# A change to a kernel

A Trainium2 kernel in raw Bass. Each change is traced through the code before it is run; then its result is given, and at the end why.

## The inputs

From the reference program:

~~~python
D_MODEL = 1024
BATCH = 1
SEQ = 256
DEPTH = 1
D_MIX = D_MODEL
GLA_HEADS = 4
GLA_HEAD_V = (D_MIX // 2) // GLA_HEADS
GLA_HEAD_K = GLA_HEAD_V // 2
GLA_GATE_RANK = 16
GLA_GATE_TAU = 16.0
GLA_CHUNK = 64
MOBA_HEADS = 4
MOBA_HEAD_DIM = (D_MIX - GLA_HEADS * GLA_HEAD_V) // MOBA_HEADS
MOBA_BLOCK = 256
MOBA_TOPK = 3
MOBA_QUERY_GROUP = 8
ROPE_THETA = 10000.0
D_FF = -(-8 * D_MODEL // (3 * 256)) * 256
EPS = 1e-6
GLA_QK = GLA_HEADS * GLA_HEAD_K
GLA_V = GLA_HEADS * GLA_HEAD_V
MOBA_W = MOBA_HEADS * MOBA_HEAD_DIM
IN_SIZES = (GLA_QK, GLA_QK, GLA_V, GLA_V, GLA_GATE_RANK, MOBA_W, MOBA_W, MOBA_W)
IN_OFFSETS = tuple(int(o) for o in np.cumsum((0,) + IN_SIZES))
D_IN_PROJ = IN_OFFSETS[-1]
kernel_name = "hymba_gla_moba_hybrid_block"
_drawn_inputs = setup_inputs
def setup_inputs(seed: int = 0) -> dict:
    key = jax.random.key(seed)
    ks = jax.random.split(key, 16)
    f32 = jnp.float32
    nrm = lambda k, shape, fan: jax.random.normal(k, shape, f32) * (fan ** -0.5)
    gain = lambda k, shape: 1.0 + 0.02 * jax.random.normal(k, shape, f32)
    x = jax.random.normal(ks[0], (BATCH, SEQ, D_MODEL), f32)
    offsets = jax.random.randint(ks[1], (BATCH, 1), 0, 1024, dtype=jnp.int32)
    positions = (offsets + jnp.arange(SEQ, dtype=jnp.int32)[None, :]).astype(jnp.int32)
    return {
        "x": x,
        "positions": positions,
        "norm1_gain": gain(ks[2], (DEPTH, D_MODEL)),
        "w_in": nrm(ks[3], (DEPTH, D_MODEL, D_IN_PROJ), D_MODEL),
        "w_gate_up": nrm(ks[4], (DEPTH, GLA_GATE_RANK, GLA_QK), GLA_GATE_RANK),
        "b_gate": 0.1 * jax.random.normal(ks[5], (DEPTH, GLA_QK), f32),
        "gla_out_gain": gain(ks[6], (DEPTH, GLA_HEAD_V)),
        "moba_out_gain": gain(ks[7], (DEPTH, MOBA_HEAD_DIM)),
        "w_out": nrm(ks[8], (DEPTH, D_MIX, D_MODEL), D_MIX),
        "norm2_gain": gain(ks[9], (DEPTH, D_MODEL)),
        "w_ffn_gate": nrm(ks[10], (DEPTH, D_MODEL, D_FF), D_MODEL),
        "w_ffn_up": nrm(ks[11], (DEPTH, D_MODEL, D_FF), D_MODEL),
        "w_ffn_down": nrm(ks[12], (DEPTH, D_FF, D_MODEL), D_FF),
        "final_norm_gain": gain(ks[13], (D_MODEL,)),
    }
def setup_inputs(seed=0):
    import zlib
    import numpy as np
    out = dict(_drawn_inputs(seed))
    spreads = {}
    factors = {'b_gate': 3.565,
     'gla_out_gain': 7.518,
     'moba_out_gain': 4.533,
     'norm2_gain': 4.757,
     'final_norm_gain': 2.75}
    for name, (base, spread) in spreads.items():
        noise = np.random.default_rng([zlib.crc32(name.encode()), seed]).standard_normal(out[name].shape)
        drawn = base * np.exp(spread * noise) if base else spread * noise
        out[name] = __import__('jax').numpy.asarray(drawn.astype(out[name].dtype))
    for name, factor in factors.items():
        out[name] = (out[name] * factor).astype(out[name].dtype)
    return out
~~~

## The kernel

This version passes the check below. Parts that the changes do not touch are left out, as marked.

~~~python
from contextlib import ExitStack
import numpy as np
import concourse.bass as bass
from concourse import mybir
P = 128
SEQ, D = 256, 1024
T = SEQ // P
KC = D // P
HEADS = 4
DV = 128
DK = 64
PAIRS = HEADS // 2
CHUNK = 64
CHUNKS = SEQ // CHUNK
RANK = 16
TAU = 16.0
QK = HEADS * DK
W = HEADS * DV
HALF = DV // 2
D_FF = 2816
EPS = 1e-6
ROPE_THETA = 10000.0
GQK, GV, GR, LOW, MQ, MK, MV = np.cumsum([0, 2 * QK, W, W, RANK, W, W]).tolist()
BLOCKS = (GQK, MQ, MK, MV, GV, GR)
FF = 256
PHASES = D_FF // FF
UNIT = 2048
RAW, RING = 3, 6
IN_UNITS, OUT_UNITS = 2 * len(BLOCKS), 4
PHASE0 = IN_UNITS + OUT_UNITS
UNITS = PHASE0 + 3 * PHASES
LOOPED = (PHASES - 3) // 2
LOW_COPIES = [P, KC, P // (2 * RANK), RANK]
SCALE = float(DV) ** -0.5
GATE_UP_BANKS = ((0, 3), (2, 3))
X2T_BANKS = (0, 3, 1, 2)
MASKED = -3.0e38
PI_BELOW = float(np.nextafter(np.float32(np.pi), np.float32(0)))
MAGIC = 1.5 * 2.0 ** 23
NORM1_ROW, NORM2_ROW, GLA_ROW, MOBA_ROW, GAIN_ROWS = 0, KC, 2 * KC, 2 * KC + 1, 2 * KC + 2
TWO_PI_BITS, TWO_PI_SCALE = 0x6487ED5110B4611A62633145C, 96
# ... lines 42 to 45 left out
        part = rest // grain * grain
# ... lines 47 to 49 left out
def phase_unit(j):
    return PHASE0 + 3 * j - (1 if j else 0)
def fill(u):
    return u // RAW + (1 if u % RAW else 0)
def build_block(nc, x, positions, norm1_gain, w_in, w_gate_up, b_gate, gla_out_gain, moba_out_gain,
                w_out, norm2_gain, w_ffn_gate, w_ffn_up, w_ffn_down, final_norm_gain, inv_freq, out):
    f32, f32r, i32 = mybir.dt.float32, mybir.dt.float32r, mybir.dt.int32
    ALU = mybir.AluOpType
    ACT = mybir.ActivationFunctionType
    AX = mybir.AxisListType
    with ExitStack() as ctx:
        def sb(name, shape, dt=f32):
            return ctx.enter_context(nc.sbuf_tensor(name, [P, *shape], dt))
        def sem(name):
            return ctx.enter_context(nc.semaphore(name))
        acc = ctx.enter_context(nc.psum_tensor("acc", [P, 4, 512], f32))
        aux = ctx.enter_context(nc.psum_tensor("aux", [P, 4, 512], f32))
        raw = sb("raw", [RAW, UNIT])
        w_hi = sb("w_hi", [RING, UNIT], f32r)
        w_lo = sb("w_lo", [RING, UNIT], f32r)
        x_sb = sb("x_sb", [T, D])
        aT_hi = sb("aT_hi", [KC, SEQ], f32r)
        aT_lo = sb("aT_lo", [KC, SEQ], f32r)
        pT_hi = sb("pT_hi", [2, SEQ], f32r)
        pT_lo = sb("pT_lo", [2, SEQ], f32r)
        ident = sb("ident", [P])
# ... lines 76 to 82 left out
        minus_half = sb("minus_half", [2 * HEADS])
# ... lines 84 to 89 left out
        cos_t = sb("cos_t", [T, HALF])
        sin_t = sb("sin_t", [T, HALF])
        ss = sb("ss", [2, T])
        ss_f = sb("ss_f", [T, 2])
        ms = sb("ms", [3, T])
        rstd = sb("rstd", [3, T])
        ss_h = sb("ss_h", [2, 2 * HEADS])
# ... lines 97 to 114 left out
        reuse_f = sb("reuse_f", [2048])
# ... lines 116 to 121 left out
        gain_f = reuse_a[:, :]
# ... lines 123 to 132 left out
        out_sb = reuse_e[:, :].rearrange("p (t n) -> p t n", t=T)
# ... lines 134 to 140 left out
        probT = reuse_f[:, 0:1536].rearrange("p (b h q) -> p b h q", b=3, h=HEADS)
        silu_r = reuse_f[:, 0:1024].rearrange("p (t h v) -> p t h v", t=T, h=HEADS)
        ang, turns, turns_lo, sin_arg = (reuse_e[:, n * T * HALF:(n + 1) * T * HALF] for n in range(4))
        x_loaded = [sem(f"x_loaded_{t}") for t in range(T)]
        rows_loaded = sem("rows_loaded")
        norm1_loaded = sem("norm1_loaded")
        low_loaded = sem("low_loaded")
        bias_loaded = sem("bias_loaded")
        first_loaded = [sem(f"first_loaded_{n}") for n in range(2)]
        up_loaded = sem("up_loaded")
        pos_loaded = sem("pos_loaded")
        gain_f_loaded = sem("gain_f_loaded")
        raw_loaded = [sem(f"raw_loaded_{s}") for s in range(RAW)]
        out_stored = sem("out_stored")
        consts_built = sem("consts_built")
        ident_built = sem("ident_built")
# ... lines 157 to 161 left out
        xT_in_psum = sem("xT_in_psum")
        xT_hi_ready = sem("xT_hi_ready")
        xT_lo_ready = sem("xT_lo_ready")
        first_hi_ready = sem("first_hi_ready")
        first_lo_ready = sem("first_lo_ready")
# ... lines 167 to 169 left out
        hi_ready = sem("hi_ready")
        lo_ready = sem("lo_ready")
        unit_used = sem("unit_used")
        ss_ready = sem("ss_ready")
        rstd_ready = sem("rstd_ready")
# ... lines 175 to 178 left out
        tile0_in_psum = sem("tile0_in_psum")
# ... lines 180 to 225 left out
        down_in_psum = sem("down_in_psum")
        x3_ready = sem("x3_ready")
        x3_sums_ready = sem("x3_sums_ready")
        gained = sem("gained")
        out_left_ready = sem("out_left_ready")
        out_right_ready = sem("out_right_ready")
        block = ctx.enter_context(nc.Block())
        @block.sync
        def _(sp):
            for t in range(T):
                sp.dma_start(x_sb[:, t, :], x[0, t * P:(t + 1) * P, :]).then_inc(x_loaded[t], 16)
            def load_unit(slot, parts):
                for dst, src in parts:
                    sp.dma_start(dst, src).then_inc(raw_loaded[slot], 16)
            def rows_unit(slot, w, row, n_rows, col, width):
                buf = raw[:, slot, :].rearrange("p (k n) -> p k n", k=n_rows)
# ... lines 242 to 250 left out
            def down_unit(slot, j):
                buf = raw[:, slot, :].rearrange("p (k n) -> p k n", k=2)
                load_unit(slot, [(buf[:, k, :], w_ffn_down[0, bass.ds(j * FF + k * P, P), :]) for k in range(2)])
            def raw_free(u):
                if isinstance(u, int) and u == RAW:
                    sp.wait_ge(first_lo_ready, 4)
                else:
                    sp.wait_ge(lo_ready, u - RAW)
            buf = raw[:, 0, :].rearrange("p (k n) -> p k n", k=4)
            for h in range(2):
                sp.dma_start(buf[:, 2 * h:2 * h + 2, :], w_in[0, 2 * h * P:2 * (h + 1) * P, BLOCKS[0]:BLOCKS[0] + 512]
                             .rearrange("(k p) n -> p k n", p=P)).then_inc(first_loaded[h], 16)
            sp.dma_start(low_raw[:, :, :], w_in[0, :, LOW:LOW + RANK].rearrange("(k p) n -> p k n", p=P)).then_inc(low_loaded, 16)
            for u in range(1, RAW):
                rows_unit(u, w_in[0], (u % 2) * 4 * P, 4, BLOCKS[u // 2], 512)
            for row, n_rows, src in ((NORM2_ROW, KC, norm2_gain.rearrange("l (k p) -> (l k) p", p=P)),
                                     (GLA_ROW, 1, gla_out_gain), (MOBA_ROW, 1, moba_out_gain)):
                sp.dma_start(other_rows[row - KC:row - KC + n_rows, :], src).then_inc(rows_loaded, 16)
            for n in range(2):
                sp.dma_start(w_up[n * RANK:(n + 1) * RANK, :], w_gate_up[0]).then_inc(up_loaded, 16)
# ... lines 271 to 293 left out
            raw_free(UNITS - 1)
            down_unit((UNITS - 1) % RAW, PHASES - 1)
            for t in range(T):
                halves = ((out_left_ready, slice(0, 512)), (out_right_ready, slice(512, D)))
                for ready, cols in (halves if t else halves[::-1]):
                    sp.wait_ge(ready, t + 1)
                    sp.dma_start(out[0, t * P:(t + 1) * P, cols], out_sb[:, t, cols]).then_inc(out_stored, 16)
            sp.wait_ge(out_stored, 16 * 2 * T)
        @block.gpsimd
        def _(pool):
            n_seq = [0]
            def then(ins):
                n_seq[0] += 1
                ins.then_inc(pool_seq, 1)
                pool.wait_ge(pool_seq, n_seq[0])
            with nc.allow_non_contiguous_dma(reason="256 positions, one per partition and tile"):
                pool.dma_start(pos_i[:, :], positions.rearrange("b (t p) -> p (b t)", p=P)).then_inc(pos_loaded, 16)
            pool.dma_start(freq[:, :], inv_freq.to_broadcast([P, HALF])).then_inc(pos_loaded, 16)
            then(nc.gpsimd.memset(ident[:, :], 0.0))
            nc.gpsimd.affine_select(out=ident[:, :], in_=ident[:, :], compare_op=ALU.not_equal, fill=1.0, base=0,
                                    pattern=[[-1, P]], channel_multiplier=1).then_inc(ident_built, 1)
            nc.gpsimd.memset(half_pi[:, :], float(np.pi / 2))
            nc.gpsimd.memset(one[:, :], 1.0)
            nc.gpsimd.memset(qdT[:, :, :, :], 0.0)
# ... lines 318 to 337 left out
            def wide_rstd(norm, t):
                pool.wait_ge(ss_ready, norm * T + t + 1)
                then(nc.gpsimd.tensor_scalar(ms[:, norm, t:t + 1], ss[:, norm, t:t + 1], 1.0 / D, EPS, ALU.mult, ALU.add))
                nc.gpsimd.tensor_tensor(rstd[:, norm, t:t + 1], ms[:, norm, t:t + 1], minus_half[:, 0:1],
                                        ALU.pow).then_inc(rstd_ready, 1)
# ... lines 343 to 349 left out
            for group in range(2):
                pool.wait_ge(ms_h_ready, group + 1)
                nc.gpsimd.tensor_tensor(rstd_h[:, group, :], ms_h[:, group, :], minus_half[:, :],
                                        ALU.pow).then_inc(rstd_h_ready, 1)
            for t in range(T):
                wide_rstd(1, t)
            for t in range(T):
                pool.wait_ge(x3_sums_ready, 2 * t + 1)
                then(nc.gpsimd.tensor_scalar(ms[:, 2, t:t + 1], ss_f[:, t, 0:1], 1.0 / D, EPS, ALU.mult, ALU.add))
                pool.wait_ge(x3_sums_ready, 2 * t + 2)
                then(nc.gpsimd.tensor_scalar(ss_f[:, t, 1:2], ss_f[:, t, 1:2], 1.0 / D, ms[:, 2, t:t + 1], ALU.mult, ALU.add))
                nc.gpsimd.tensor_tensor(rstd[:, 2, t:t + 1], ss_f[:, t, 1:2], minus_half[:, 0:1],
                                        ALU.pow).then_inc(rstd_ready, 1)
        @block.tensor
        def _(pe):
            def product(dst, k, t, right_hi, right_lo, first, last, left_hi=aT_hi, left_lo=aT_lo):
                tok = slice(t * P, (t + 1) * P)
                nc.tensor.matmul(dst, left_hi[:, k, tok], right_hi, start=first, stop=False)
                nc.tensor.matmul(dst, left_hi[:, k, tok], right_lo, start=False, stop=False)
                return nc.tensor.matmul(dst, left_lo[:, k, tok], right_hi, start=False, stop=last)
            def unit_ready(u):
                pe.wait_ge(hi_ready, u)
                pe.wait_ge(lo_ready, u)
            def weights(slot, width, k, lo=0, hi=None):
                hi = width if hi is None else hi
                return (w_hi[:, slot, k * width + lo:k * width + hi], w_lo[:, slot, k * width + lo:k * width + hi])
            pe.wait_ge(ident_built, 1)
            pe.wait_ge(norm1_loaded, 16)
            nc.tensor.transpose(acc[:, 3, NORM1_ROW:NORM1_ROW + KC], gain_rows[0:KC, :],
                                ident[0:KC, 0:KC]).then_inc(gains_in_psum, 1)
            def warm_up(n):
                for _ in range(n):
                    nc.tensor.transpose(acc[:, 2, 0:P], ident[:, :], ident[:, :])
            warm_up(4)
            for t in range(T):
                pe.wait_ge(x_loaded[t], 16)
                for bank in range(4):
                    for k in (2 * bank, 2 * bank + 1):
                        last = nc.tensor.transpose(aux[:, bank, (k % 2) * SEQ + t * P:(k % 2) * SEQ + (t + 1) * P],
                                                   x_sb[:, t, k * P:(k + 1) * P], ident[:, :])
                    if t == T - 1:
                        last.then_inc(xT_in_psum, 1)
            warm_up(8)
            def first_unit():
                for k in range(4):
                    pe.wait_ge(xT_hi_ready, k + 1)
                    pe.wait_ge(xT_lo_ready, k + 1)
                    pe.wait_ge(first_hi_ready, k + 1)
                    pe.wait_ge(first_lo_ready, k + 1)
                    for t in range(T):
                        last = product(acc[:, t, :], k, t, *weights(0, 512, k), k == 0, False)
                last.then_inc(unit_used, 1)
            def other_gains():
                pe.wait_ge(gains_ready, 1)
                pe.wait_ge(rows_loaded, 48)
                nc.tensor.transpose(acc[:, 3, 0:GAIN_ROWS - KC], other_rows[0:GAIN_ROWS - KC, :],
                                    ident[0:GAIN_ROWS - KC, 0:GAIN_ROWS - KC]).then_inc(gains_in_psum, 1)
# ... lines 407 to 416 left out
            def in_unit(u, midway=()):
                b, h = u // 2, u % 2
                unit_ready(u)
                if b == 1 and h == 0:
                    pe.wait_ge(lowT_ready, 1)
                    pe.wait_ge(gains_ready, 2)
                if b >= 2 and h == 0:
                    pe.wait_ge(block_ready, 2 * (b - 1))
                for t in range(T):
                    for k in range(4):
                        last = product(acc[:, 2 * (b % 2) + t, :], 4 * h + k, t, *weights(u % RING, 512, k),
                                       h == 0 and k == 0, h == 1 and k == 3)
                    if h == 1 and t == 0:
                        last.then_inc(tile0_in_psum, 1)
                    if t == 0:
                        for step in midway:
                            step()
                last.then_inc(unit_used, 1)
            def transposes(bank, blocks):
                for n, src in enumerate(blocks):
                    last = nc.tensor.transpose(aux[:, bank, n * P:(n + 1) * P], src, ident[:, :])
                return last
# ... lines 439 to 461 left out
            def moba_transposed(which):
                pe.wait_ge(rotated, which + 1)
                if which == 1:
                    pe.wait_ge(mT_by_act, 1)
                    pe.wait_ge(mT_by_dve, 1)
                for n, bank in enumerate((3, 0)):
                    transposes(bank, [m_rot[:, which, t, h, :] for h in (2 * n, 2 * n + 1)
                                      for t in range(T)]).then_inc(mT_in_psum, 1)
# ... lines 470 to 567 left out
                    pe.wait_ge(hiddenT_lo_ready, j - 1)
                transposes(1, [hidden[:, t, k * P:(k + 1) * P] for k in range(2)
                               for t in range(T)]).then_inc(hiddenT_in_psum, 1)
            def down(slot, j, tiles=range(T), first=False, last=False):
                pe.wait_ge(hiddenT_hi_ready, j)
                pe.wait_ge(hiddenT_lo_ready, j)
                hi, lo = (aT_hi, aT_lo) if last else (pT_hi, pT_lo)
                for t in tiles:
                    for n in range(2):
                        for k in range(2):
                            ins = product(acc[:, 2 * t + n, :], k, t, *weights(slot, D, k, 512 * n, 512 * n + 512),
                                          first and k == 0, last and k == 1, hi, lo)
                        if last:
                            ins.then_inc(down_in_psum, 1)
                if not last and tiles[-1] == T - 1:
                    ins.then_inc(unit_used, 1)
            def gate_up_phase(j, u, slot, parity):
                unit_ready(u)
                gate_up(slot % RING, 0, 0, parity)
                hidden_transposed(j)
                gate_up(slot % RING, 0, 1, parity)
                unit_ready(u + 1)
                for t in range(T):
                    gate_up((slot + 1) % RING, 1, t, parity)
            def ffn_phase(j, u, slot, parity, first=False):
                gate_up_phase(j, u, slot, parity)
                unit_ready(u + 2)
                down((slot + 2) % RING, j, first=first)
            midway = {3: [cumulate], 6: [lambda: moba_transposed(0)], 7: [lambda: moba_transposed(1)],
                      9: [probs_transposed], 10: [gla_updates], 11: [lambda: heads_transposed(0, (3, 0)), gla_outputs]}
            after = {0: [gate_low, other_gains], 1: [logits], 4: [gla_transposed], 6: [gla_scores],
                     7: [moba_scores], 9: [moba_outputs]}
            for u in range(IN_UNITS):
                if u == 0:
                    first_unit()
                else:
                    in_unit(u, midway.get(u, ()))
                for step in after.get(u, ()):
                    step()
            for t in range(T):
# ... lines 608 to 633 left out
                    ffn_phase(i * 2 + (2 + a), i * 6 + phase_unit(2 + a), phase_unit(2 + a), a)
            j, u = PHASES - 1, phase_unit(PHASES - 1)
            gate_up_phase(j, u, u, j % 2)
            unit_ready(u + 2)
            down((u + 2) % RING, j, tiles=(0,))
            hidden_transposed(PHASES)
            down((u + 2) % RING, j, tiles=(1,))
            unit_ready(UNITS - 1)
            down((UNITS - 1) % RING, PHASES, last=True)
        @block.scalar
        def _(act):
            n_seq = [0]
            def then(ins):
                n_seq[0] += 1
                ins.then_inc(act_seq, 1)
                act.wait_ge(act_seq, n_seq[0])
            act.dma_start(gain_rows[0:KC, :], norm1_gain.rearrange("l (k p) -> (l k) p", p=P)).then_inc(norm1_loaded, 16)
            nc.scalar.preload_act_table(ACT.Exp)
            def split_as(slot, fills, used=None):
                act.wait_ge(raw_loaded[slot % RAW], fills * 32)
                if used is not None:
                    act.wait_ge(unit_used, used)
                nc.scalar.copy(w_hi[:, slot % RING, :], raw[:, slot % RAW, :]).then_inc(hi_ready, 1)
            def split(u):
                split_as(u, fill(u), u - RING + 1 if u >= RING else None)
            def sum_squares(norm, t):
                nc.scalar.activation(reuse_f[:, t * D:(t + 1) * D], x_sb[:, t, :], ACT.Square,
                                     accum_out=ss[:, norm, t:t + 1]).then_inc(ss_ready, 1)
# ... lines 662 to 670 left out
            def take_xT(chunks):
                for k in chunks:
                    act.wait_ge(xT_in_psum, k // 2 + 1)
                    nc.scalar.mul(aT_hi[:, k, :], aux[:, k // 2, (k % 2) * SEQ:(k % 2 + 1) * SEQ],
                                  gains[:, NORM1_ROW + k:NORM1_ROW + k + 1]).then_inc(xT_hi_ready, 1)
            def split_first(half):
                act.wait_ge(first_loaded[half], 16)
                for k in (2 * half, 2 * half + 1):
                    nc.scalar.copy(w_hi[:, 0, k * 512:(k + 1) * 512], raw[:, 0, k * 512:(k + 1) * 512]).then_inc(first_hi_ready, 1)
            act.wait_ge(gains_ready, 1)
            take_xT((0, 1))
            split_first(0)
            take_xT((2, 3))
            split_first(1)
            take_xT((4, 5, 6, 7))
            act.wait_ge(low_loaded, 16)
            nc.scalar.copy(low_w[:, :, :, 0, :], low_raw[:, :, :].unsqueeze(2).to_broadcast(LOW_COPIES)).then_inc(low_hi_ready, 1)
            split(1)
            for t in range(T):
                act.wait_ge(x_loaded[t], 16)
                sum_squares(0, t)
            split(2)
            split(3)
            take_block(0, gqk)
            act.wait_ge(logits_ready, 1)
# ... lines 696 to 798 left out
            def take_hiddenT(dst):
                nc.scalar.copy(dst, aux[:, 1, :].rearrange("p (k s) -> p k s", k=2)).then_inc(hiddenT_hi_ready, 1)
            def ffn_phase(j, u, fills, slot, parity, n_units=3):
                act.wait_ge(hiddenT_in_psum, j)
                act.wait_ge(unit_used, u)
                take_hiddenT(pT_hi[:, :, :])
                for n in range(n_units):
                    split_as(slot + 3 + n, fills - (0 if (slot + n) % RAW else 1), u + (n + 4 - RING))
                take_gate(j, u, parity)
            ffn_phase(1, phase_unit(1), fill(phase_unit(2) + 1), phase_unit(1), 1)
            with act.Fori(0, LOOPED) as i:
# ... lines 810 to 812 left out
            ffn_phase(PHASES - 1, phase_unit(PHASES - 1), fill(phase_unit(PHASES) + 1), phase_unit(PHASES - 1),
                      (PHASES - 1) % 2, n_units=1)
            act.wait_ge(hiddenT_in_psum, PHASES)
            take_hiddenT(aT_hi[:, 0:2, :])
            def x3_squares(n):
                t, cols = n // 2, slice((n % 2) * 512, (n % 2 + 1) * 512)
                act.wait_ge(x3_ready, n + 1)
                nc.scalar.activation(reuse_f[:, n * 512:(n + 1) * 512], x_sb[:, t, cols], ACT.Square,
                                     accum_out=ss_f[:, t, n % 2:n % 2 + 1]).then_inc(x3_sums_ready, 1)
            def out_right(t):
                act.wait_ge(rstd_ready, 2 * T + t + 1)
                act.wait_ge(gained, 2 * t + 2)
                nc.scalar.mul(out_sb[:, t, 512:D], out_sb[:, t, 512:D], rstd[:, 2, t:t + 1]).then_inc(out_right_ready, 1)
            for n in range(3):
                x3_squares(n)
            out_right(0)
            x3_squares(3)
            out_right(1)
        @block.vector
        def _(dve):
            n_seq = [0]
            def then(ins):
                n_seq[0] += 1
                ins.then_inc(dve_seq, 1)
                dve.wait_ge(dve_seq, n_seq[0])
            def split(u, slot=None):
                slot = u if slot is None else slot
                dve.wait_ge(hi_ready, u)
                nc.vector.tensor_tensor(w_lo[:, slot % RING, :], raw[:, slot % RAW, :],
                                        w_hi[:, slot % RING, :].bitcast(f32), ALU.subtract).then_inc(lo_ready, 1)
            def lo_of_scaled(out_lo, src, gain, hi):
                return nc.vector.scalar_tensor_tensor(out=out_lo, in0=src, scalar=gain, in1=hi.bitcast(f32),
                                                      op0=ALU.mult, op1=ALU.subtract)
            def take_xT(chunks):
                for k in chunks:
                    dve.wait_ge(xT_hi_ready, k // 2 * 2 + 2)
                    lo_of_scaled(aT_lo[:, k, :], aux[:, k // 2, (k % 2) * SEQ:(k % 2 + 1) * SEQ],
                                 gains[:, NORM1_ROW + k:NORM1_ROW + k + 1], aT_hi[:, k, :]).then_inc(xT_lo_ready, 1)
            def split_first(k):
                dve.wait_ge(first_hi_ready, k + 1)
                cols = slice(k * 512, (k + 1) * 512)
                nc.vector.tensor_tensor(w_lo[:, 0, cols], raw[:, 0, cols], w_hi[:, 0, cols].bitcast(f32),
                                        ALU.subtract).then_inc(first_lo_ready, 1)
            dve.wait_ge(gains_in_psum, 1)
            nc.vector.tensor_copy(gains[:, 0:KC], acc[:, 3, 0:KC]).then_inc(gains_ready, 1)
            dve.wait_ge(gains_ready, 1)
            for k in range(4):
                take_xT((k,))
                split_first(k)
            take_xT((4, 5, 6, 7))
            split(1)
            dve.wait_ge(low_in_psum, 1)
            nc.vector.tensor_copy(lowT[0:2 * RANK, :], acc[0:2 * RANK, 2, 0:SEQ]).then_inc(lowT_ready, 1)
            dve.wait_ge(gains_in_psum, 2)
            nc.vector.tensor_copy(gains[:, KC:GAIN_ROWS], acc[:, 3, 0:GAIN_ROWS - KC]).then_inc(gains_ready, 1)
            split(2)
            split(3)
# ... lines 870 to 1008 left out
            def residual(t, n, ready):
                cols = slice(512 * n, 512 * n + 512)
                nc.vector.tensor_tensor(x_sb[:, t, cols], acc[:, 2 * t + n, :], x_sb[:, t, cols], ALU.add).then_inc(ready, 1)
# ... lines 1012 to 1035 left out
            def take_hiddenT(j, hi, lo):
                dve.wait_ge(hiddenT_hi_ready, j)
                nc.vector.tensor_tensor(lo, aux[:, 1, :].rearrange("p (k s) -> p k s", k=2), hi.bitcast(f32),
                                        ALU.subtract).then_inc(hiddenT_lo_ready, 1)
            def ffn_phase(j, u, slot, parity, n_units=3):
                take_hiddenT(j, pT_hi[:, :, :], pT_lo[:, :, :])
                for n in range(n_units):
                    split(u + 3 + n, slot + 3 + n)
                take_up(j, parity)
# ... lines 1045 to 1049 left out
            ffn_phase(PHASES - 1, phase_unit(PHASES - 1), phase_unit(PHASES - 1), (PHASES - 1) % 2, n_units=1)
            take_hiddenT(PHASES, aT_hi[:, 0:2, :], aT_lo[:, 0:2, :])
            def x3_part(n):
                dve.wait_ge(down_in_psum, n + 1)
                residual(n // 2, n % 2, x3_ready)
            def gain_part(n):
                t, cols = n // 2, slice((n % 2) * 512, (n % 2 + 1) * 512)
                dve.wait_ge(x3_ready, n + 1)
                nc.vector.tensor_tensor(out_sb[:, t, cols], x_sb[:, t, cols], gain_f[:, cols], ALU.mult).then_inc(gained, 1)
            def out_left(t):
                dve.wait_ge(rstd_ready, 2 * T + t + 1)
                dve.wait_ge(gained, 2 * t + 1)
                nc.vector.tensor_scalar(out_sb[:, t, 0:512], out_sb[:, t, 0:512], rstd[:, 2, t:t + 1], None,
                                        ALU.mult).then_inc(out_left_ready, 1)
            dve.wait_ge(gain_f_loaded, 16)
            for n in range(3):
                x3_part(n)
                gain_part(n)
            x3_part(3)
            out_left(0)
            gain_part(3)
            out_left(1)
_INS = ["x", "positions", "norm1_gain", "w_in", "w_gate_up", "b_gate", "gla_out_gain", "moba_out_gain", "w_out",
        "norm2_gain", "w_ffn_gate", "w_ffn_up", "w_ffn_down", "final_norm_gain"]
def kernel(**inputs):
# ... lines 1075 to 1081 left out
    args = [nc.dram_tensor(f"in_{name}", a.shape, _mybir.dt.from_np(a.dtype), kind="ExternalInput").ap()
            for name, a in arrays.items()]
    out = nc.dram_tensor("out", (1, SEQ, D), _mybir.dt.float32, kind="ExternalOutput").ap()
# ... lines 1085 to 1088 left out
~~~

## The check

Each version is built for the chip and then run in the instruction-level simulator with its race detector on. The run must end, and the outputs must be finite and agree with the reference within bounds. A version can fail by a data race, a semaphore race, a deadlock, NaN or inf, wrong values, a read of memory that it has not written, or a refusal by the build. The simulator fills memory that was never written with NaN and refuses most reads of bytes that still belong to an earlier tile.

## Change 1, to the kernel above

~~~diff
--- before.py
+++ after.py
@@ -27,6 +27,8 @@
 UNIT = 2048
 RAW, RING = 3, 6
 IN_UNITS, OUT_UNITS = 2 * len(BLOCKS), 4
+EARLY = 2
+X_PARTS = 4
 PHASE0 = IN_UNITS + OUT_UNITS
 UNITS = PHASE0 + 3 * PHASES
 LOOPED = (PHASES - 3) // 2
@@ -34,6 +36,8 @@
 SCALE = float(DV) ** -0.5
 GATE_UP_BANKS = ((0, 3), (2, 3))
 X2T_BANKS = (0, 3, 1, 2)
+X3_PARTS = ((0, 0, 512), (0, 512, 1024), (1, 0, 512), (1, 512, 768), (1, 768, 1024))
+SHARE = (512, 576)
 MASKED = -3.0e38
 PI_BELOW = float(np.nextafter(np.float32(np.pi), np.float32(0)))
 MAGIC = 1.5 * 2.0 ** 23
@@ -90,7 +94,8 @@
         cos_t = sb("cos_t", [T, HALF])
         sin_t = sb("sin_t", [T, HALF])
         ss = sb("ss", [2, T])
-        ss_f = sb("ss_f", [T, 2])
+        ss_f = sb("ss_f", [len(X3_PARTS)])
+        ms_f = sb("ms_f", [len(X3_PARTS)])
         ms = sb("ms", [3, T])
         rstd = sb("rstd", [3, T])
         ss_h = sb("ss_h", [2, 2 * HEADS])
@@ -141,12 +146,12 @@
         probT = reuse_f[:, 0:1536].rearrange("p (b h q) -> p b h q", b=3, h=HEADS)
         silu_r = reuse_f[:, 0:1024].rearrange("p (t h v) -> p t h v", t=T, h=HEADS)
         ang, turns, turns_lo, sin_arg = (reuse_e[:, n * T * HALF:(n + 1) * T * HALF] for n in range(4))
-        x_loaded = [sem(f"x_loaded_{t}") for t in range(T)]
+        x_loaded = [sem(f"x_loaded_{p}") for p in range(X_PARTS)]
         rows_loaded = sem("rows_loaded")
         norm1_loaded = sem("norm1_loaded")
         low_loaded = sem("low_loaded")
         bias_loaded = sem("bias_loaded")
-        first_loaded = [sem(f"first_loaded_{n}") for n in range(2)]
+        first_loaded = [sem(f"first_loaded_{n}") for n in range(4 * EARLY)]
         up_loaded = sem("up_loaded")
         pos_loaded = sem("pos_loaded")
         gain_f_loaded = sem("gain_f_loaded")
@@ -232,8 +237,20 @@
         block = ctx.enter_context(nc.Block())
         @block.sync
         def _(sp):
-            for t in range(T):
-                sp.dma_start(x_sb[:, t, :], x[0, t * P:(t + 1) * P, :]).then_inc(x_loaded[t], 16)
+            def x_part(p):
+                cols = slice(p * 2 * P, (p + 1) * 2 * P)
+                sp.dma_start(x_sb[:, :, cols], x[0, :, cols].rearrange("(t p) n -> p t n", p=P)).then_inc(x_loaded[p], 16)
+            def first_part(n):
+                sp.dma_start(raw[:, n // 4, (n % 4) * 512:(n % 4 + 1) * 512],
+                             w_in[0, n * P:(n + 1) * P, BLOCKS[0]:BLOCKS[0] + 512]).then_inc(first_loaded[n], 16)
+            x_part(0)
+            for n in range(2):
+                first_part(n)
+            x_part(1)
+            for n in range(2, 4):
+                first_part(n)
+            x_part(2)
+            x_part(3)
             def load_unit(slot, parts):
                 for dst, src in parts:
                     sp.dma_start(dst, src).then_inc(raw_loaded[slot], 16)
@@ -252,16 +269,14 @@
                 buf = raw[:, slot, :].rearrange("p (k n) -> p k n", k=2)
                 load_unit(slot, [(buf[:, k, :], w_ffn_down[0, bass.ds(j * FF + k * P, P), :]) for k in range(2)])
             def raw_free(u):
-                if isinstance(u, int) and u == RAW:
-                    sp.wait_ge(first_lo_ready, 4)
+                if isinstance(u, int) and u < RAW + EARLY:
+                    sp.wait_ge(first_lo_ready, 4 * (u - RAW + 1))
                 else:
-                    sp.wait_ge(lo_ready, u - RAW)
-            buf = raw[:, 0, :].rearrange("p (k n) -> p k n", k=4)
-            for h in range(2):
-                sp.dma_start(buf[:, 2 * h:2 * h + 2, :], w_in[0, 2 * h * P:2 * (h + 1) * P, BLOCKS[0]:BLOCKS[0] + 512]
-                             .rearrange("(k p) n -> p k n", p=P)).then_inc(first_loaded[h], 16)
+                    sp.wait_ge(lo_ready, u - RAW - EARLY + 1)
+            for n in range(4, 4 * EARLY):
+                first_part(n)
             sp.dma_start(low_raw[:, :, :], w_in[0, :, LOW:LOW + RANK].rearrange("(k p) n -> p k n", p=P)).then_inc(low_loaded, 16)
-            for u in range(1, RAW):
+            for u in range(EARLY, RAW):
                 rows_unit(u, w_in[0], (u % 2) * 4 * P, 4, BLOCKS[u // 2], 512)
             for row, n_rows, src in ((NORM2_ROW, KC, norm2_gain.rearrange("l (k p) -> (l k) p", p=P)),
                                      (GLA_ROW, 1, gla_out_gain), (MOBA_ROW, 1, moba_out_gain)):
@@ -294,10 +309,8 @@
             raw_free(UNITS - 1)
             down_unit((UNITS - 1) % RAW, PHASES - 1)
             for t in range(T):
-                halves = ((out_left_ready, slice(0, 512)), (out_right_ready, slice(512, D)))
-                for ready, cols in (halves if t else halves[::-1]):
-                    sp.wait_ge(ready, t + 1)
-                    sp.dma_start(out[0, t * P:(t + 1) * P, cols], out_sb[:, t, cols]).then_inc(out_stored, 16)
+                sp.wait_ge(out_left_ready, t + 1)
+                sp.dma_start(out[0, t * P:(t + 1) * P, 0:SHARE[t]], out_sb[:, t, 0:SHARE[t]]).then_inc(out_stored, 16)
             sp.wait_ge(out_stored, 16 * 2 * T)
         @block.gpsimd
         def _(pool):
@@ -306,12 +319,12 @@
                 n_seq[0] += 1
                 ins.then_inc(pool_seq, 1)
                 pool.wait_ge(pool_seq, n_seq[0])
+            then(nc.gpsimd.memset(ident[:, :], 0.0))
+            nc.gpsimd.affine_select(out=ident[:, :], in_=ident[:, :], compare_op=ALU.not_equal, fill=1.0, base=0,
+                                    pattern=[[-1, P]], channel_multiplier=1).then_inc(ident_built, 1)
             with nc.allow_non_contiguous_dma(reason="256 positions, one per partition and tile"):
                 pool.dma_start(pos_i[:, :], positions.rearrange("b (t p) -> p (b t)", p=P)).then_inc(pos_loaded, 16)
             pool.dma_start(freq[:, :], inv_freq.to_broadcast([P, HALF])).then_inc(pos_loaded, 16)
-            then(nc.gpsimd.memset(ident[:, :], 0.0))
-            nc.gpsimd.affine_select(out=ident[:, :], in_=ident[:, :], compare_op=ALU.not_equal, fill=1.0, base=0,
-                                    pattern=[[-1, P]], channel_multiplier=1).then_inc(ident_built, 1)
             nc.gpsimd.memset(half_pi[:, :], float(np.pi / 2))
             nc.gpsimd.memset(one[:, :], 1.0)
             nc.gpsimd.memset(qdT[:, :, :, :], 0.0)
@@ -353,13 +366,13 @@
                                         ALU.pow).then_inc(rstd_h_ready, 1)
             for t in range(T):
                 wide_rstd(1, t)
-            for t in range(T):
-                pool.wait_ge(x3_sums_ready, 2 * t + 1)
-                then(nc.gpsimd.tensor_scalar(ms[:, 2, t:t + 1], ss_f[:, t, 0:1], 1.0 / D, EPS, ALU.mult, ALU.add))
-                pool.wait_ge(x3_sums_ready, 2 * t + 2)
-                then(nc.gpsimd.tensor_scalar(ss_f[:, t, 1:2], ss_f[:, t, 1:2], 1.0 / D, ms[:, 2, t:t + 1], ALU.mult, ALU.add))
-                nc.gpsimd.tensor_tensor(rstd[:, 2, t:t + 1], ss_f[:, t, 1:2], minus_half[:, 0:1],
-                                        ALU.pow).then_inc(rstd_ready, 1)
+            for n, (t, lo, hi) in enumerate(X3_PARTS):
+                pool.wait_ge(x3_sums_ready, n + 1)
+                then(nc.gpsimd.tensor_scalar(ms_f[:, n:n + 1], ss_f[:, n:n + 1], 1.0 / D,
+                                             ms_f[:, n - 1:n] if lo else EPS, ALU.mult, ALU.add))
+                if hi == D:
+                    nc.gpsimd.tensor_tensor(rstd[:, 2, t:t + 1], ms_f[:, n:n + 1], minus_half[:, 0:1],
+                                            ALU.pow).then_inc(rstd_ready, 1)
         @block.tensor
         def _(pe):
             def product(dst, k, t, right_hi, right_lo, first, last, left_hi=aT_hi, left_lo=aT_lo):
@@ -368,8 +381,8 @@
                 nc.tensor.matmul(dst, left_hi[:, k, tok], right_lo, start=False, stop=False)
                 return nc.tensor.matmul(dst, left_lo[:, k, tok], right_hi, start=False, stop=last)
             def unit_ready(u):
-                pe.wait_ge(hi_ready, u)
-                pe.wait_ge(lo_ready, u)
+                pe.wait_ge(hi_ready, u - EARLY + 1)
+                pe.wait_ge(lo_ready, u - EARLY + 1)
             def weights(slot, width, k, lo=0, hi=None):
                 hi = width if hi is None else hi
                 return (w_hi[:, slot, k * width + lo:k * width + hi], w_lo[:, slot, k * width + lo:k * width + hi])
@@ -380,25 +393,25 @@
             def warm_up(n):
                 for _ in range(n):
                     nc.tensor.transpose(acc[:, 2, 0:P], ident[:, :], ident[:, :])
-            warm_up(4)
-            for t in range(T):
-                pe.wait_ge(x_loaded[t], 16)
-                for bank in range(4):
-                    for k in (2 * bank, 2 * bank + 1):
-                        last = nc.tensor.transpose(aux[:, bank, (k % 2) * SEQ + t * P:(k % 2) * SEQ + (t + 1) * P],
+            warm_up(10)
+            def x_transposed(part):
+                pe.wait_ge(x_loaded[part], 16)
+                for k in (2 * part, 2 * part + 1):
+                    for t in range(T):
+                        last = nc.tensor.transpose(aux[:, part, (k % 2) * SEQ + t * P:(k % 2) * SEQ + (t + 1) * P],
                                                    x_sb[:, t, k * P:(k + 1) * P], ident[:, :])
-                    if t == T - 1:
-                        last.then_inc(xT_in_psum, 1)
-            warm_up(8)
-            def first_unit():
-                for k in range(4):
-                    pe.wait_ge(xT_hi_ready, k + 1)
-                    pe.wait_ge(xT_lo_ready, k + 1)
-                    pe.wait_ge(first_hi_ready, k + 1)
-                    pe.wait_ge(first_lo_ready, k + 1)
-                    for t in range(T):
-                        last = product(acc[:, t, :], k, t, *weights(0, 512, k), k == 0, False)
-                last.then_inc(unit_used, 1)
+                last.then_inc(xT_in_psum, 1)
+            def first_rows(k):
+                pe.wait_ge(xT_hi_ready, k + 1)
+                pe.wait_ge(xT_lo_ready, k + 1)
+                pe.wait_ge(first_hi_ready, k + 1)
+                pe.wait_ge(first_lo_ready, k + 1)
+                for t in range(T):
+                    last = product(acc[:, t, :], k, t, *weights(k // 4, 512, k % 4), k == 0, k == KC - 1)
+                    if k == KC - 1 and t == 0:
+                        last.then_inc(tile0_in_psum, 1)
+                if k % 4 == 3:
+                    last.then_inc(unit_used, 1)
             def other_gains():
                 pe.wait_ge(gains_ready, 1)
                 pe.wait_ge(rows_loaded, 48)
@@ -568,19 +581,22 @@
                     pe.wait_ge(hiddenT_lo_ready, j - 1)
                 transposes(1, [hidden[:, t, k * P:(k + 1) * P] for k in range(2)
                                for t in range(T)]).then_inc(hiddenT_in_psum, 1)
-            def down(slot, j, tiles=range(T), first=False, last=False):
+            def down_part(slot, t, lo_col, hi_col, first=False, last=False):
+                left = (aT_hi, aT_lo) if last else (pT_hi, pT_lo)
+                n = lo_col // 512
+                for k in range(2):
+                    ins = product(acc[:, 2 * t + n, lo_col - 512 * n:hi_col - 512 * n], k, t,
+                                  *weights(slot, D, k, lo_col, hi_col), first and k == 0, last and k == 1, *left)
+                return ins
+            def hiddenT_ready(j):
                 pe.wait_ge(hiddenT_hi_ready, j)
                 pe.wait_ge(hiddenT_lo_ready, j)
-                hi, lo = (aT_hi, aT_lo) if last else (pT_hi, pT_lo)
-                for t in tiles:
+            def down(slot, j, first=False):
+                hiddenT_ready(j)
+                for t in range(T):
                     for n in range(2):
-                        for k in range(2):
-                            ins = product(acc[:, 2 * t + n, :], k, t, *weights(slot, D, k, 512 * n, 512 * n + 512),
-                                          first and k == 0, last and k == 1, hi, lo)
-                        if last:
-                            ins.then_inc(down_in_psum, 1)
-                if not last and tiles[-1] == T - 1:
-                    ins.then_inc(unit_used, 1)
+                        last = down_part(slot, t, 512 * n, 512 * n + 512, first)
+                last.then_inc(unit_used, 1)
             def gate_up_phase(j, u, slot, parity):
                 unit_ready(u)
                 gate_up(slot % RING, 0, 0, parity)
@@ -595,13 +611,24 @@
                 down((slot + 2) % RING, j, first=first)
             midway = {3: [cumulate], 6: [lambda: moba_transposed(0)], 7: [lambda: moba_transposed(1)],
                       9: [probs_transposed], 10: [gla_updates], 11: [lambda: heads_transposed(0, (3, 0)), gla_outputs]}
-            after = {0: [gate_low, other_gains], 1: [logits], 4: [gla_transposed], 6: [gla_scores],
-                     7: [moba_scores], 9: [moba_outputs]}
-            for u in range(IN_UNITS):
-                if u == 0:
-                    first_unit()
-                else:
-                    in_unit(u, midway.get(u, ()))
+            after = {4: [gla_transposed], 6: [gla_scores], 7: [moba_scores], 9: [moba_outputs]}
+            x_transposed(0)
+            warm_up(6)
+            first_rows(0)
+            x_transposed(1)
+            first_rows(1)
+            first_rows(2)
+            x_transposed(2)
+            x_transposed(3)
+            for k in range(3, 6):
+                first_rows(k)
+            gate_low()
+            other_gains()
+            for k in range(6, KC):
+                first_rows(k)
+            logits()
+            for u in range(EARLY, IN_UNITS):
+                in_unit(u, midway.get(u, ()))
                 for step in after.get(u, ()):
                     step()
             for t in range(T):
@@ -634,12 +661,21 @@
                     ffn_phase(i * 2 + (2 + a), i * 6 + phase_unit(2 + a), phase_unit(2 + a), a)
             j, u = PHASES - 1, phase_unit(PHASES - 1)
             gate_up_phase(j, u, u, j % 2)
+            before, final = (u + 2) % RING, (UNITS - 1) % RING
             unit_ready(u + 2)
-            down((u + 2) % RING, j, tiles=(0,))
+            hiddenT_ready(j)
+            for n in range(2):
+                down_part(before, 0, 512 * n, 512 * n + 512)
             hidden_transposed(PHASES)
-            down((u + 2) % RING, j, tiles=(1,))
+            down_part(before, 1, 0, 512)
+            down_part(before, 1, 512, 768)
             unit_ready(UNITS - 1)
-            down((UNITS - 1) % RING, PHASES, last=True)
+            hiddenT_ready(PHASES)
+            for t, lo, hi in X3_PARTS[:3]:
+                down_part(final, t, lo, hi, last=True).then_inc(down_in_psum, 1)
+            down_part(before, 1, 768, D)
+            for t, lo, hi in X3_PARTS[3:]:
+                down_part(final, t, lo, hi, last=True).then_inc(down_in_psum, 1)
         @block.scalar
         def _(act):
             n_seq = [0]
@@ -673,23 +709,30 @@
                     act.wait_ge(xT_in_psum, k // 2 + 1)
                     nc.scalar.mul(aT_hi[:, k, :], aux[:, k // 2, (k % 2) * SEQ:(k % 2 + 1) * SEQ],
                                   gains[:, NORM1_ROW + k:NORM1_ROW + k + 1]).then_inc(xT_hi_ready, 1)
-            def split_first(half):
-                act.wait_ge(first_loaded[half], 16)
-                for k in (2 * half, 2 * half + 1):
-                    nc.scalar.copy(w_hi[:, 0, k * 512:(k + 1) * 512], raw[:, 0, k * 512:(k + 1) * 512]).then_inc(first_hi_ready, 1)
+            def split_first(n):
+                act.wait_ge(first_loaded[n], 16)
+                cols = slice((n % 4) * 512, (n % 4 + 1) * 512)
+                nc.scalar.copy(w_hi[:, n // 4, cols], raw[:, n // 4, cols]).then_inc(first_hi_ready, 1)
             act.wait_ge(gains_ready, 1)
-            take_xT((0, 1))
+            take_xT((0,))
             split_first(0)
-            take_xT((2, 3))
+            take_xT((1,))
             split_first(1)
-            take_xT((4, 5, 6, 7))
+            take_xT((2,))
+            split_first(2)
+            take_xT((3,))
+            split_first(3)
+            take_xT((4, 5))
+            split_first(4)
+            take_xT((6, 7))
+            split_first(5)
             act.wait_ge(low_loaded, 16)
             nc.scalar.copy(low_w[:, :, :, 0, :], low_raw[:, :, :].unsqueeze(2).to_broadcast(LOW_COPIES)).then_inc(low_hi_ready, 1)
-            split(1)
+            split_first(6)
+            split_first(7)
+            split(2)
             for t in range(T):
-                act.wait_ge(x_loaded[t], 16)
                 sum_squares(0, t)
-            split(2)
             split(3)
             take_block(0, gqk)
             act.wait_ge(logits_ready, 1)
@@ -815,19 +858,22 @@
             act.wait_ge(hiddenT_in_psum, PHASES)
             take_hiddenT(aT_hi[:, 0:2, :])
             def x3_squares(n):
-                t, cols = n // 2, slice((n % 2) * 512, (n % 2 + 1) * 512)
+                t, lo, hi = X3_PARTS[n]
                 act.wait_ge(x3_ready, n + 1)
-                nc.scalar.activation(reuse_f[:, n * 512:(n + 1) * 512], x_sb[:, t, cols], ACT.Square,
-                                     accum_out=ss_f[:, t, n % 2:n % 2 + 1]).then_inc(x3_sums_ready, 1)
-            def out_right(t):
+                nc.scalar.activation(reuse_f[:, t * D + lo:t * D + hi], x_sb[:, t, lo:hi], ACT.Square,
+                                     accum_out=ss_f[:, n:n + 1]).then_inc(x3_sums_ready, 1)
+            def out_right(t, n_gained):
                 act.wait_ge(rstd_ready, 2 * T + t + 1)
-                act.wait_ge(gained, 2 * t + 2)
-                nc.scalar.mul(out_sb[:, t, 512:D], out_sb[:, t, 512:D], rstd[:, 2, t:t + 1]).then_inc(out_right_ready, 1)
+                act.wait_ge(gained, n_gained)
+                nc.scalar.mul(out_sb[:, t, SHARE[t]:D], out_sb[:, t, SHARE[t]:D], rstd[:, 2, t:t + 1]).then_inc(out_right_ready, 1)
+                act.wait_ge(out_right_ready, t + 1)
+                act.dma_start(out[0, t * P:(t + 1) * P, SHARE[t]:D], out_sb[:, t, SHARE[t]:D]).then_inc(out_stored, 16)
             for n in range(3):
                 x3_squares(n)
-            out_right(0)
+            out_right(0, 2)
             x3_squares(3)
-            out_right(1)
+            x3_squares(4)
+            out_right(1, 5)
         @block.vector
         def _(dve):
             n_seq = [0]
@@ -837,7 +883,7 @@
                 dve.wait_ge(dve_seq, n_seq[0])
             def split(u, slot=None):
                 slot = u if slot is None else slot
-                dve.wait_ge(hi_ready, u)
+                dve.wait_ge(hi_ready, u - EARLY + 1)
                 nc.vector.tensor_tensor(w_lo[:, slot % RING, :], raw[:, slot % RAW, :],
                                         w_hi[:, slot % RING, :].bitcast(f32), ALU.subtract).then_inc(lo_ready, 1)
             def lo_of_scaled(out_lo, src, gain, hi):
@@ -845,13 +891,13 @@
                                                       op0=ALU.mult, op1=ALU.subtract)
             def take_xT(chunks):
                 for k in chunks:
-                    dve.wait_ge(xT_hi_ready, k // 2 * 2 + 2)
+                    dve.wait_ge(xT_hi_ready, k + 1)
                     lo_of_scaled(aT_lo[:, k, :], aux[:, k // 2, (k % 2) * SEQ:(k % 2 + 1) * SEQ],
                                  gains[:, NORM1_ROW + k:NORM1_ROW + k + 1], aT_hi[:, k, :]).then_inc(xT_lo_ready, 1)
-            def split_first(k):
-                dve.wait_ge(first_hi_ready, k + 1)
-                cols = slice(k * 512, (k + 1) * 512)
-                nc.vector.tensor_tensor(w_lo[:, 0, cols], raw[:, 0, cols], w_hi[:, 0, cols].bitcast(f32),
+            def split_first(n):
+                dve.wait_ge(first_hi_ready, n + 1)
+                slot, cols = n // 4, slice((n % 4) * 512, (n % 4 + 1) * 512)
+                nc.vector.tensor_tensor(w_lo[:, slot, cols], raw[:, slot, cols], w_hi[:, slot, cols].bitcast(f32),
                                         ALU.subtract).then_inc(first_lo_ready, 1)
             dve.wait_ge(gains_in_psum, 1)
             nc.vector.tensor_copy(gains[:, 0:KC], acc[:, 3, 0:KC]).then_inc(gains_ready, 1)
@@ -859,8 +905,11 @@
             for k in range(4):
                 take_xT((k,))
                 split_first(k)
-            take_xT((4, 5, 6, 7))
-            split(1)
+            take_xT((4, 5))
+            split_first(4)
+            take_xT((6, 7))
+            for n in range(5, 4 * EARLY):
+                split_first(n)
             dve.wait_ge(low_in_psum, 1)
             nc.vector.tensor_copy(lowT[0:2 * RANK, :], acc[0:2 * RANK, 2, 0:SEQ]).then_inc(lowT_ready, 1)
             dve.wait_ge(gains_in_psum, 2)
@@ -1050,25 +1099,29 @@
             ffn_phase(PHASES - 1, phase_unit(PHASES - 1), phase_unit(PHASES - 1), (PHASES - 1) % 2, n_units=1)
             take_hiddenT(PHASES, aT_hi[:, 0:2, :], aT_lo[:, 0:2, :])
             def x3_part(n):
+                t, lo, hi = X3_PARTS[n]
+                bank = 2 * t + lo // 512
                 dve.wait_ge(down_in_psum, n + 1)
-                residual(n // 2, n % 2, x3_ready)
+                nc.vector.tensor_tensor(x_sb[:, t, lo:hi], acc[:, bank, lo - lo // 512 * 512:hi - lo // 512 * 512],
+                                        x_sb[:, t, lo:hi], ALU.add).then_inc(x3_ready, 1)
             def gain_part(n):
-                t, cols = n // 2, slice((n % 2) * 512, (n % 2 + 1) * 512)
+                t, lo, hi = X3_PARTS[n]
                 dve.wait_ge(x3_ready, n + 1)
-                nc.vector.tensor_tensor(out_sb[:, t, cols], x_sb[:, t, cols], gain_f[:, cols], ALU.mult).then_inc(gained, 1)
-            def out_left(t):
+                nc.vector.tensor_tensor(out_sb[:, t, lo:hi], x_sb[:, t, lo:hi], gain_f[:, lo:hi], ALU.mult).then_inc(gained, 1)
+            def out_left(t, n_gained):
                 dve.wait_ge(rstd_ready, 2 * T + t + 1)
-                dve.wait_ge(gained, 2 * t + 1)
-                nc.vector.tensor_scalar(out_sb[:, t, 0:512], out_sb[:, t, 0:512], rstd[:, 2, t:t + 1], None,
+                dve.wait_ge(gained, n_gained)
+                nc.vector.tensor_scalar(out_sb[:, t, 0:SHARE[t]], out_sb[:, t, 0:SHARE[t]], rstd[:, 2, t:t + 1], None,
                                         ALU.mult).then_inc(out_left_ready, 1)
             dve.wait_ge(gain_f_loaded, 16)
             for n in range(3):
                 x3_part(n)
                 gain_part(n)
-            x3_part(3)
-            out_left(0)
-            gain_part(3)
-            out_left(1)
+            out_left(0, 2)
+            for n in range(3, 5):
+                x3_part(n)
+                gain_part(n)
+            out_left(1, 5)
 _INS = ["x", "positions", "norm1_gain", "w_in", "w_gate_up", "b_gate", "gla_out_gain", "moba_out_gain", "w_out",
         "norm2_gain", "w_ffn_gate", "w_ffn_up", "w_ffn_down", "final_norm_gain"]
 def kernel(**inputs):
~~~

### Trace

1. The diff, hunk by hunk:
 - Constants: EARLY=2, X_PARTS=4, X3_PARTS (five parts), SHARE=(512,576).
 - `ss_f` becomes [5]; `ms_f` [5] is new.
 - Semaphores: four `x_loaded`, eight `first_loaded`.
 - sync: x loaded by column parts; units 0 and 1 by `first_part(n)` into raw slots 0 and 1; `raw_free` shifted; the general loop starts at unit 2; output stores split by SHARE.
 - gpsimd: ident built before the DMAs; final norm chained over parts through `ms_f`.
 - tensor: `unit_ready` shifted by EARLY-1; `x_transposed`, `first_rows` (acc banks 0 and 1, slots 0 and 1), a new start order, `down_part`, and a reordered tail on acc banks 0-3.
 - scalar: `split_first(n)` for eight parts, `split(1)` gone, `x_loaded` waits gone before `sum_squares`, two output DMAs.
 - vector: shifted `split` wait, `take_xT` wait `k + 1`, split tail.

2. x parts. `cols = slice(p*2*P, (p+1)*2*P)` gives 0:256, 256:512, 512:768, 768:1024, each for both tiles. `x_transposed(part)` waits for `x_loaded[part]` at 16 and reads chunks 2·part and 2·part+1, exactly those columns. `sum_squares` has lost its wait, but ACT has already passed `xT_in_psum` ≥ 4 in `take_xT((6, 7))`, and PE gave that after all four x waits. The bytes have landed.

3. hi/lo numbering. Units 0 and 1 now count in `first_hi_ready` and `first_lo_ready`, 8 each. Unit 2 gives `hi_ready` = 1; `unit_ready(2)` waits 2-2+1=1. Unit 48 waits 47, and units 2..48 number 47. `raw_free(3)` waits first_lo 4, `raw_free(4)` waits 8, `raw_free(5)` waits lo_ready 1 (unit 2). All agree. `unit_used` rises at k=3 and k=7, so it is 2 after two units, as before.

4. Does the raw fill count follow too? ACT's `split_as` does `act.wait_ge(raw_loaded[slot % RAW], fills * 32)`, and `split(u)` passes `fill(u)`. That function is `u // RAW + (1 if u % RAW else 0)` and no hunk touches it. The hunk offsets around it (+4 between old lines 39 and 90) leave no room for an unseen edit.
 - Slot 0: unit 0 never counted in `raw_loaded[0]`. Unit 3 is fill 1, and fill(3)=1. Agrees.
 - Slot 2: unit 2 is fill 1, unit 5 fill 2; fill gives 1 and 2. Agrees.
 - Slot 1, before: unit 1 fill 1 by `for u in range(1, RAW)`, unit 4 fill 2, fill(4)=1+1=2.
 - Slot 1, now: `for u in range(EARLY, RAW)` covers only u=2. Unit 1 goes through `first_part(4..7)`, which increments `first_loaded[n]`, never `raw_loaded[1]`. Unit 4 is therefore the first fill and brings 32, while fill(4)·32 = 64.

5. Can a later load make up the missing 32? The next user of slot 1 is unit 7. `raw_free(7)` waits `lo_ready` ≥ 7-3-2+1 = 3, meaning units 2, 3 and 4 have been split low. DVE's `split(4)` waits `hi_ready` ≥ 3, which needs ACT's copy of unit 4, which waits `raw_loaded[1]` ≥ 64, which needs unit 7. That is a closed cycle over sync, ACT and DVE. The calls of `split(4)` lie in left-out lines, so the same count is tested on a printed call.

6. Printed FFN call: `ffn_phase(1, phase_unit(1), fill(phase_unit(2) + 1), phase_unit(1), 1)`. phase_unit(1)=18, phase_unit(2)=21, fill(22)=8. For n=0, slot 21%3=0: fills 8-1=7, and units 3,6,...,21 are 7 fills. For n=1, slot 22%3=1: it waits 8 fills = 256, but units 4,7,...,22 are 7 fills = 224. Unit 25 would supply it; `raw_free(25)` waits lo_ready 21, units 2..22, hence unit 22 itself. It is the same cycle, so even on printed lines alone ACT cannot pass. The left-out sync lines 271-293 are unchanged (offset +15 on both sides) and previously needed unit 1's fill to balance.

7. DVE `take_xT` wait. Before, k=4 waited for `xT_hi_ready` 6, so ACT had left bank 2. Now k=4 waits 5, while ACT issues k=5 on the same aux bank 2. Both are reads of disjoint columns. The Trainium skill's PSUM page says a ScalarE read and a VectorE read of one bank and quadrant at once raise a collision. So this is a real hazard on silicon, open from k=0 on. No bytes are shared and neither side writes, so whether the race detector reports read against read is not settled by the printed text.

8. Tail. `down_in_psum` = 4 lets DVE read acc bank 3, columns 0:256, while PE writes columns 256:512 of that bank for part 4. That is a second bank hazard, but it lies past the stall of steps 5 and 6. The final norm chain is sound in numbers: n=1, 3 and 4 take `ms_f[:, n-1:n]`, written under `then`; n=0 and n=2 take EPS. `gained` 2 covers tile 0, 5 covers tile 1. `out_stored` receives four stores, 64 = 16·2·T.

9. Startup order. PE `first_rows(0)` needs only ACT and DVE k=0 work fed by `x_transposed(0)`. Rows 1 and 2 need `xT_in_psum` 1 and 2, both given before them. Row 3 also lives in aux bank 1; rows 4 and 5 need part 2, already issued. `gate_low`'s own waits are left out; ACT gives `low_hi_ready` without needing PE past x part 3. No cycle shows there.

10. Weighing. The `raw_loaded[1]` count is one fill short on every schedule, with ACT, DVE and sync waiting on each other from unit 4, and provably at unit 22. The bank overlap of step 7 comes earlier in time but depends on the detector flagging two reads. The forecast is a hang.

Verdict before the run: it deadlocks (chance of passing: 3 in 100).

### Result

The version failed with a data race.

~~~text
PsumBankConflict: PSUM bank conflict (core 0): DVE READ(aux) and the earlier Activation READ(aux) both use PSUM bank 4, partitions 0-31, and nothing orders them: the earlier instruction is Activation instruction #4 and engine DVE is only synchronized with Activation instructions through #2.
Prior Instruction I-1484 : ACT Activation wait:S[xT_in_psum]>=1 out=[dt.float32r@aT_hi_set+256:[[2048, 128], [1, 256]]] in=[dt.float32@aux_set+256:[[2048, 128], [1, 256]], 0, dt.float32@gains_set+1:[[18, 128], [1, 1]], 0] func=ActivationFunctionType.Identity  update:S[xT_hi_ready]++1
Current Instruction I-1835 : DVE TensorScalarPtr wait:S[xT_hi_ready]>=1 out=[dt.float32r@aT_lo_set:[[2048, 128], [1, 256]]] in=[dt.float32@aux_set:[[2048, 128], [1, 256]], dt.float32@gains_set:[[18, 128], [1, 1]], dt.float32@aT_hi_set:[[2048, 128], [1, 256]]] op0=AluOpType.mult reverse0=False op1=AluOpType.subtract reverse1=False apply_transpose=False is_tensor_scalar_addr=False is_scalar_tensor_tensor=True is_tensor_tensor_scan=False negate_second_output=False  update:S[xT_lo_ready]++1
~~~

## Why change 1 failed

Another version passed the same check. Against the failing version:

~~~diff
--- before.py
+++ after.py
@@ -54,7 +54,7 @@
 def phase_unit(j):
     return PHASE0 + 3 * j - (1 if j else 0)
 def fill(u):
-    return u // RAW + (1 if u % RAW else 0)
+    return u // RAW + (1 if u % RAW >= EARLY else 0)
 def build_block(nc, x, positions, norm1_gain, w_in, w_gate_up, b_gate, gla_out_gain, moba_out_gain,
                 w_out, norm2_gain, w_ffn_gate, w_ffn_up, w_ffn_down, final_norm_gain, inv_freq, out):
     f32, f32r, i32 = mybir.dt.float32, mybir.dt.float32r, mybir.dt.int32
@@ -674,8 +674,10 @@
             for t, lo, hi in X3_PARTS[:3]:
                 down_part(final, t, lo, hi, last=True).then_inc(down_in_psum, 1)
             down_part(before, 1, 768, D)
-            for t, lo, hi in X3_PARTS[3:]:
-                down_part(final, t, lo, hi, last=True).then_inc(down_in_psum, 1)
+            down_part(final, 1, 512, 768, last=True).then_inc(down_in_psum, 1)
+            for k in range(2):
+                last = product(aux[:, 2, 0:256], k, 1, *weights(final, D, k, 768, D), k == 0, k == 1, aT_hi, aT_lo)
+            last.then_inc(down_in_psum, 1)
         @block.scalar
         def _(act):
             n_seq = [0]
@@ -714,13 +716,11 @@
                 cols = slice((n % 4) * 512, (n % 4 + 1) * 512)
                 nc.scalar.copy(w_hi[:, n // 4, cols], raw[:, n // 4, cols]).then_inc(first_hi_ready, 1)
             act.wait_ge(gains_ready, 1)
-            take_xT((0,))
+            take_xT((0, 1))
             split_first(0)
-            take_xT((1,))
             split_first(1)
-            take_xT((2,))
+            take_xT((2, 3))
             split_first(2)
-            take_xT((3,))
             split_first(3)
             take_xT((4, 5))
             split_first(4)
@@ -846,7 +846,7 @@
                 act.wait_ge(unit_used, u)
                 take_hiddenT(pT_hi[:, :, :])
                 for n in range(n_units):
-                    split_as(slot + 3 + n, fills - (0 if (slot + n) % RAW else 1), u + (n + 4 - RING))
+                    split_as(slot + 3 + n, fills + (1 if (slot + n) % RAW >= EARLY else 0), u + (n + 4 - RING))
                 take_gate(j, u, parity)
             ffn_phase(1, phase_unit(1), fill(phase_unit(2) + 1), phase_unit(1), 1)
             with act.Fori(0, LOOPED) as i:
@@ -891,7 +891,7 @@
                                                       op0=ALU.mult, op1=ALU.subtract)
             def take_xT(chunks):
                 for k in chunks:
-                    dve.wait_ge(xT_hi_ready, k + 1)
+                    dve.wait_ge(xT_hi_ready, k // 2 * 2 + 2)
                     lo_of_scaled(aT_lo[:, k, :], aux[:, k // 2, (k % 2) * SEQ:(k % 2 + 1) * SEQ],
                                  gains[:, NORM1_ROW + k:NORM1_ROW + k + 1], aT_hi[:, k, :]).then_inc(xT_lo_ready, 1)
             def split_first(n):
@@ -1100,10 +1100,12 @@
             take_hiddenT(PHASES, aT_hi[:, 0:2, :], aT_lo[:, 0:2, :])
             def x3_part(n):
                 t, lo, hi = X3_PARTS[n]
-                bank = 2 * t + lo // 512
                 dve.wait_ge(down_in_psum, n + 1)
-                nc.vector.tensor_tensor(x_sb[:, t, lo:hi], acc[:, bank, lo - lo // 512 * 512:hi - lo // 512 * 512],
-                                        x_sb[:, t, lo:hi], ALU.add).then_inc(x3_ready, 1)
+                if n < 4:
+                    residual(t, lo // 512, x3_ready)
+                else:
+                    dve.wait_ge(x3_ready, n)
+                    nc.vector.tensor_tensor(x_sb[:, t, lo:hi], aux[:, 2, 0:hi - lo], x_sb[:, t, lo:hi], ALU.add).then_inc(x3_ready, 1)
             def gain_part(n):
                 t, lo, hi = X3_PARTS[n]
                 dve.wait_ge(x3_ready, n + 1)
~~~

The weakened wait `dve.wait_ge(xT_hi_ready, k + 1)` causes the conflict. Chunks k=0 and k=1 share one bank of `aux`, which the message calls PSUM bank 4. ScalarE raises `xT_hi_ready` to 1 after chunk 0. It can then run `split_first(0)` and the `nc.scalar.mul` of chunk 1, which is I-1484, reading `aux_set+256`. VectorE's I-1835 waits for `xT_hi_ready` at 1 only and reads `aux_set` in the same bank. The message says VectorE is synchronized through Activation #2, while the other read is #4, so nothing orders them.

The rule is one bank and quadrant shared with nothing ordering the two accesses, not shared bytes: two reads of disjoint columns still count. It comes from the message, and the Trainium skill's PSUM page agrees.

The repair restores `k // 2 * 2 + 2`. Chunk 0 now waits for 2, so both ScalarE reads of the bank are complete, and each later pair is handled the same way. This cures the overlap. Regrouping into `take_xT((0, 1))` and `take_xT((2, 3))` is not needed for the order; it likely only lets VectorE start sooner.

A chip can be harmed too: the PSUM page measured a ScalarE read against a VectorE read on one bank and quadrant as raising `PSUM_COLLISION`, mostly with wrong data.

The trace in hindsight. Step 7 found the exact lines and even said "open from k=0 on", then left it open whether the detector reports "read against read". The page cited there counts two reads as a collision, so the doubt had little support. Step 10 then placed a stall at unit 4 above a conflict at the first chunk. It treated the conflict as merely possible, though no semaphore orders the pair on any schedule. The earlier kernel's `k // 2 * 2 + 2` was the protection removed.

The hang of steps 4 to 6 recounts correctly but was not run, since the conflict stopped the run first. The passing version does not have it: `fill(4)` is 1, and the first FFN phase waits for 7, 7 and 8 fills.

The acc bank 3 hazard of step 8 was likewise not run. The passing version sends the last part's final product to `aux[:, 2, 0:256]`, and `residual` takes all of bank 3 once, with `dve.wait_ge(x3_ready, n)` before the second add.

To carry over. When a wait between two engines that read one PSUM bank is loosened to per-chunk counts, check that the other engine's next chunk lies in a different bank or quadrant, since unordered reads against reads of one bank and quadrant conflict. Rank such an unordered pair by where it first occurs, ahead of a stall that comes later.
